# A change to a kernel

A Trainium2 kernel in Tile. Each change is traced through the code before it is run; then its result is given, and at the end why.

## The inputs

From the reference program:

~~~python
D_MODEL = 1024
BATCH = 1
SEQ = 1024
DEPTH = 1
HEAD_DIM = 64
ATTN_GROUPS = ((128, 1), (512, 4), (2048, 16))
N_GROUPS = len(ATTN_GROUPS)
ATTN_HEADS_PER_GROUP = 4
ATTN_GROUP_WIDTH = ATTN_HEADS_PER_GROUP * HEAD_DIM
Q_BLOCK = 128
ROPE_THETA = 10000.0
RWKV_HEADS = 8
RWKV_WIDTH = RWKV_HEADS * HEAD_DIM
DECAY_LORA = 32
ICLR_LORA = 32
GATE_LORA = 96
RWKV_GN_EPS = 64e-5
D_FF = 4 * D_MODEL
PLE_DIM = 256
NORM_EPS = 1e-6
ATTN_QKV_COLS = 3 * N_GROUPS * ATTN_GROUP_WIDTH
RWKV_SPLITS = (RWKV_WIDTH, 2 * RWKV_WIDTH, 3 * RWKV_WIDTH,
               3 * RWKV_WIDTH + DECAY_LORA, 3 * RWKV_WIDTH + DECAY_LORA + ICLR_LORA)
RWKV_COLS = 3 * RWKV_WIDTH + DECAY_LORA + ICLR_LORA + GATE_LORA
GATE_COLS = 2 * D_MODEL
IN_COLS = ATTN_QKV_COLS + RWKV_COLS + GATE_COLS
kernel_name = 'hybrid_dilated_attn_rwkv7_gated_block'
~~~

The reference program's inputs, by name, type and shape:

~~~text
x: float32 [1, 1024, 1024]
p: float32 [1, 1, 1024, 256]
mix_pre_norm: float32 [1, 1024]
w_in: float32 [1, 1024, 6048]
rwkv_mu: float32 [1, 1696]
rwkv_w0: float32 [1, 512]
rwkv_w2: float32 [1, 32, 512]
rwkv_a0: float32 [1, 512]
rwkv_a2: float32 [1, 32, 512]
rwkv_g2: float32 [1, 96, 512]
rwkv_k_k: float32 [1, 512]
rwkv_k_a: float32 [1, 512]
rwkv_r_k: float32 [1, 8, 64]
rwkv_ln_w: float32 [1, 512]
rwkv_ln_b: float32 [1, 512]
w_attn_up: float32 [1, 256, 1024]
w_rwkv_up: float32 [1, 512, 1024]
w_out: float32 [1, 1024, 1024]
mix_post_norm: float32 [1, 1024]
ffn_pre_norm: float32 [1, 1024]
w_ff_in: float32 [1, 1024, 4096]
w_ff_out: float32 [1, 4096, 1024]
ffn_post_norm: float32 [1, 1024]
w_ple: float32 [1, 256, 1024]
w_ple_gate: float32 [1, 1024, 1024]
ple_post_norm: float32 [1, 1024]
~~~

## The kernel

This version passes the check below. Parts that the changes do not touch are left out, as marked.

~~~python
import math
from contextlib import ExitStack
import numpy as np
import concourse.bass as bass
import concourse.tile as tile
from concourse import mybir
from concourse._compat import with_exitstack
F32 = mybir.dt.float32
F32R = mybir.dt.float32r
AF = mybir.ActivationFunctionType
OP = mybir.AluOpType
PSUM = bass.MemoryType.PSUM
DRAM = bass.MemoryType.DRAM
D = 1024
T = 1024
KT = D // 128
HD = 64
DILS = (1, 4, 16)
CH = 64
NCH = T // CH
RW = 512
NU = RW // 128
FF = 4096
EPS = 1e-6
GN_EPS = 64e-5
# ... lines 26 to 33 stand in the diff
@with_exitstack
def layer(ctx: ExitStack, tc: tile.TileContext, x, pT, wz, wup, w_out, wff1, w_ff2, w_ple, w_pleg,
          lora, prm, gains, cst, rope, out):
    nc = tc.nc
    V, S, G, PE, SY = nc.vector, nc.scalar, nc.gpsimd, nc.tensor, nc.sync
    const = ctx.enter_context(tc.tile_pool(name="const", bufs=1))
# ... lines 40 to 47 stand in the diff
    eps = cs[:, C_EPS:C_EPS + 1]
    omu = const.tile([128, 14], F32, name="omu")
    V.tensor_scalar(omu, pr[:, 0:14], -1.0, 1.0, op0=OP.mult, op1=OP.add)
    oka = const.tile([128, NU], F32, name="oka")
    V.tensor_scalar(oka, pr[:, P_KA:P_KA + NU], -1.0, 1.0, op0=OP.mult, op1=OP.add)
# ... lines 53 to 60 stand in the diff
        hi = wpool.tile([128, 1024], F32R, name="wh")
        S.activation(hi[:, :n], raw[:, :n], AF.Copy)
        lo = wpool.tile([128, 1024], F32R, name="wl")
        G.tensor_tensor(lo[:, :n], raw[:, :n], hi[:, :n], OP.subtract)
        return hi, lo
    def mm3(ps, pairs):
        n = len(pairs)
        for i, (ah, al, bh, bl) in enumerate(pairs):
            PE.matmul(ps, ah, bh, start=i == 0, stop=False)
            PE.matmul(ps, ah, bl, start=False, stop=False)
            PE.matmul(ps, al, bh, start=False, stop=i == n - 1)
    def rstd_of(ss, name):
        r = small.tile([128, 1], F32, name=name)
        S.activation(r, ss, AF.Sqrt, bias=eps, scale=1.0 / D)
# ... lines 75 to 84 left out
    psum = ctx.enter_context(tc.tile_pool(name="ps", bufs=1, space=PSUM))
    ust = ExitStack()
    upool = ust.enter_context(tc.tile_pool(name="u", bufs=1, side="right"))
    uT = [[upool.tile([128, KT, 512], F32R, name=f"u{p}{h}") for h in range(2)] for p in "hl"]
    with tc.tile_pool(name="xin", bufs=2) as xp:
        g0 = xp.tile([128, D], F32, name="g0", bufs=1)
        SY.dma_start(g0, gains[0:1, :].to_broadcast([128, D]))
        for i in range(8):
            xt = xp.tile([128, D], F32, name="xt", bufs=3)
            SY.dma_start(xt, x[i * 128:(i + 1) * 128, :])
            jk = xp.tile([128, D], F32, name="jk")
            ss = small.tile([128, 1], F32, name="ss")
            S.activation(jk, xt, AF.Square, accum_out=ss)
            r = rstd_of(ss, "rs")
            V.scalar_tensor_tensor(jk, xt, r, g0, op0=OP.mult, op1=OP.mult)
# ... lines 100 to 122 stand in the diff
        for h in range(2):
            ps = psum.tile([128, 512], F32, name="z", tag="z", bufs=3)
            mm3(ps[:m], [(hi[:, k * 128:k * 128 + m], lo[:, k * 128:k * 128 + m],
                          uT[0][h][:, k, :], uT[1][h][:, k, :]) for k in range(KT)])
            res.append(ps)
        return res
    def shifted(wi, dst, mu, om, m=128):
        ps = zmm(wi, m)
        for h in range(2):
            S.activation(dst[:m, h * 512:(h + 1) * 512], ps[h][:m], AF.Copy, scale=om[:m])
        V.scalar_tensor_tensor(dst[:m, 1:513], ps[0][:m], mu[:m], dst[:m, 1:513],
                               op0=OP.mult, op1=OP.add)
        V.scalar_tensor_tensor(dst[:m, 513:1024], ps[1][:m, 0:511], mu[:m], dst[:m, 513:1024],
                               op0=OP.mult, op1=OP.add)
    gate_n = [0]
    def gates(n):
        for _ in range(n):
            j = gate_n[0]
            if j == 16:
                return
# ... lines 143 to 157 stand in the diff
        for n, nm, pc in ((0, "r", P_MUR), (1, "k", P_MUK), (2, "v", P_MUV)):
            t = rtile([128, T], nm, nm)
            shifted(2 + 3 * w + n, t, pr[:, pc + w:pc + w + 1], omu[:, pc + w:pc + w + 1])
            t3.append(t)
# ... lines 162 to 201 stand in the diff
        S.activation(tmp, k, AF.Square, scale=pc(P_KK))
        S.activation(En, Ep, AF.Exp, scale=DECAY)
# ... lines 204 to 210 stand in the diff
        S.activation(rnf, rnf, AF.Sqrt)
# ... lines 212 to 222 stand in the diff
        V.tensor_tensor(AR[:, :, 64:128], c3(r), c3(Ep), OP.mult)
        G.tensor_tensor(kk, kk, a, OP.mult)
        V.tensor_tensor(BK[:, :, 0:64], c3(kk), c3(En), OP.mult)
# ... lines 226 to 247 stand in the diff
            for i in range(4):
# ... lines 249 to 314 stand in the diff
            zs = small.tile([64, 2, 64], F32, name="zs", bufs=2)
# ... lines 316 to 322 stand in the diff
                for h in range(2):
                    hp = slice(64 * h, 64 * h + 64)
                    PE.matmul(s3[hp, :], BT[:, c, hp], UV[:, c, hp], start=True, stop=True)
            if c % 8 == 0:
# ... lines 327 to 395 stand in the diff
        cosS = rope_sb[:, 0, :]
        sinS = rope_sb[:, 1, :]
        base = 14 + (g * 2 + hp) * 3
# ... lines 399 to 410 stand in the diff
            G.tensor_tensor(sw, sw, sinS, OP.mult)
            V.tensor_tensor(z, z, sw, OP.add)
            qk.append(z)
        q, k = qk
        vt = rtile([128, T], "v", "v")
        ps = zmm(base + 2)
# ... lines 417 to 431 stand in the diff
                sps = [psum.tile([128, 2, 256], F32, name="sc", tag=f"m{h}") for h in range(2)]
            first = b % (L // 128) == 0 if L >= 128 else True
            nk = 1 if first else 2
            msk = bdm if g == 2 else (band[:, 128:256] if first else band)
            n = nk * 128
# ... lines 437 to 440 left out
            for h in range(2):
                hs = slice(64 * h, 64 * h + 64)
# ... lines 443 to 446 left out
            nm = small.tile([128, 2], F32, name="nm")
# ... lines 448 to 451 left out
            tp = psum.tile([128, 4, 128], F32, name="pt", tag=f"s{1 + b % 2}")
# ... lines 453 to 462 left out
            if b % 4 == 0:
                po = psum.tile([128, 4, 128], F32, name="po", tag="s3")
            for h in range(2):
                hs = slice(64 * h, 64 * h + 64)
                for j in range(nk):
                    PE.matmul(po[:, b % 4, hs], P[:, 2 * h + j, :], vk[:, k0 // 128 + j, hs],
                              start=j == 0, stop=j == nk - 1)
# ... lines 470 to 490 stand in the diff
        rw2 = rtile([4, T], "row2", "a")
# ... lines 492 to 511 stand in the diff
        else:
            V.tensor_copy(den, t2)
        wgt.append(wg)
    V.reciprocal(den, den)
    for g in range(3):
        V.tensor_tensor(wgt[g], wgt[g], den, OP.mult)
        cg = reorder(wgt[g], g, 1)
        d = DILS[g]
        for hp in range(2):
# ... lines 521 to 525 left out
            for b in range(2):
# ... lines 527 to 532 left out
                else:
                    dst = OA[hp].rearrange("p (i r) -> p r i", r=d)[:, b * (d // 2):(b + 1) * (d // 2), :]
                    V.tensor_tensor(dst, dst, ps.rearrange("p (r i) -> p r i", i=L), OP.add)
    ust.close()
    mg = ctx.enter_context(tc.tile_pool(name="mg", bufs=1, side="right", reuse_waits="tile"))
    mT = [[mg.tile([128, KT, 512], F32R, name=f"mt{p}{h}", tag=f"mt{p}{h}") for h in range(2)]
          for p in "hl"]
    oaT = []
    for hp in range(2):
        hi = rtile([128, T], "oah", ("r", "Ep")[hp], F32R)
        lo = rtile([128, T], "oal", ("k", "En")[hp], F32R)
        S.activation(hi, OA[hp], AF.Copy)
        V.tensor_tensor(lo, OA[hp], hi, OP.subtract)
        oaT.append((hi, lo))
    orT = []
# ... lines 548 to 559 stand in the diff
    zi = [0]
    def bank(tags=("s1", "s2", "s3")):
        zi[0] += 1
        return psum.tile([128, 512], F32, name="bk", tag=tags[zi[0] % len(tags)])
    def zbank():
        return psum.tile([128, 512], F32, name="z", tag="z", bufs=3)
    for j in range(8):
        hi, lo = wload(wup[j], 768)
        ga = rtile([128, T], "ga", ("a", "tmp")[j % 2])
# ... lines 569 to 572 left out
        for h in range(2):
            hs = slice(h * 512, h * 512 + 512)
# ... lines 575 to 580 left out
            S.activation(mT[0][h][:, j, :], ga[:, hs], AF.Copy)
            V.tensor_tensor(mT[1][h][:, j, :], ga[:, hs], mT[0][h][:, j, :], OP.subtract)
    def load_half(src, kt, c, hi, lo):
        raw = wpool.tile([128, 1024], F32, name="wr")
        r3 = raw.rearrange("p (k c) -> p k c", k=2)
        SY.dma_start(r3, src[kt * 128:(kt + 2) * 128, c * 512:(c + 1) * 512].rearrange(
            "(k p) c -> p k c", p=128))
        S.activation(hi, r3, AF.Copy)
        G.tensor_tensor(lo, r3, hi, OP.subtract)
# ... lines 590 to 604 stand in the diff
        res = []
        for i in range(4):
            load_half(w_out, 2 * i, c, k2(pcs[i]), k2(pcs[4 + i]))
            for k in range(2):
                res.append((k2(pcs[i])[:, k, :], k2(pcs[4 + i])[:, k, :]))
        return res
    full = slice(0, 1024)
    half = (slice(0, 512), slice(512, 1024))
    wo0 = wo_half(0, GA)
    ss0 = const.tile([128, 8], F32, name="ss0")
    y0 = [rtile([128, 2, 512], "y0", t) for t in ("r", "k", "Ep", "En")]
    for i in range(8):
        if i == 1:
            wo1 = wo_half(1, GB)
        h, ts = i // 4, slice((i % 4) * 128, (i % 4) * 128 + 128)
# ... lines 620 to 626 stand in the diff
    SY.dma_start(gm, gains[1:2, :].to_broadcast([128, D]))
    SY.dma_start(gf, gains[2:3, :].to_broadcast([128, D]))
    pc0 = pieces(GA, "f0", F32R)
    fT = [[None, None], [None, None]]
# ... lines 631 to 655 left out
    def ss2(srcs, name, jks):
# ... lines 657 to 659 left out
        ss = small.tile([128, 1], F32, name="ss")
        V.tensor_tensor(ss, sc[:, 0:1], sc[:, 1:2], OP.add)
        return rstd_of(ss, name)
    for i in range(8):
        h, ts = i // 4, slice((i % 4) * 128, (i % 4) * 128 + 128)
        if i == 4:
            for p in range(2):
                fT[p][1] = mg.tile([128, KT, 512], F32R, name=f"f1{p}", tag=f"mt{'hl'[p]}0")
        xt = rtile([128, D], "xt", ("tmp", "Y")[i % 2])
# ... lines 669 to 676 stand in the diff
        r = rstd_of(ss, "rs")
        for c, y in ((1, ps), (0, y0[i // 2][:, i % 2])):
            V.scalar_tensor_tensor(hh[c], y, r, gm[:, half[c]], op0=OP.mult, op1=OP.mult)
            V.tensor_tensor(hh[c], hh[c], xt[:, half[c]], OP.add)
            SY.dma_start(h_scr[i][:, half[c]], hh[c])
        r = ss2(hh, "rs", [xt[:, half[0]], xt[:, half[1]]])
        for c in range(2):
# ... lines 684 to 690 stand in the diff
    w2 = pieces(GB, "w2", F32R)
    w2h, w2l = w2[0:4], w2[4:8]
    NG = FF // 512
    def wsplit(src, outs):
        raw = wpool.tile([128, 1024], F32, name="wr")
        SY.dma_start(raw, src)
        for hi, lo, sl in outs:
# ... lines 698 to 704 stand in the diff
            for h in range(2):
                ps = zbank()
# ... lines 707 to 713 stand in the diff
                V.tensor_tensor(h1[1][:, j, h, :], f2, h1[0][:, j, h, :], OP.subtract)
        for k in range(4):
            wsplit(w_ff2[(4 * g + k) * 128:(4 * g + k + 1) * 128, :], [(w2h[k], w2l[k], full)])
        for i in range(8):
            h, ts = i // 4, slice((i % 4) * 128, (i % 4) * 128 + 128)
            for c in range(2):
                ps = bank()
                mm3(ps, [(h1[0][:, k, h, ts], h1[1][:, k, h, ts], w2h[k][:, half[c]], w2l[k][:, half[c]])
# ... lines 722 to 726 left out
    pg = pieces(GA, "wpg", F32R)
# ... lines 728 to 734 left out
    sgr = mg.tile([128, 4, D], F32, name="sgr", tag="mth1")
    jkr = mg.tile([128, 4, D], F32, name="jkr", tag="mtl1")
    g4 = jkr[:, 0]
    SY.dma_start(g4, gains[4:5, :].to_broadcast([128, D]))
    for k in range(2):
        wsplit(pT[k * 128:(k + 1) * 128, :], [(pTs[0][k], pTs[1][k], full)])
        wsplit(w_ple[k * 128:(k + 1) * 128, :], [(wpe[0][k], wpe[1][k], full)])
    h2T = {}
    def finish(i):
# ... lines 744 to 750 stand in the diff
        hi = wpool.tile([128, KT, 128], F32R, name="wh")
        lo = wpool.tile([128, KT, 128], F32R, name="wl")
        put_T(a, hi, lo, 0)
        h2T[i] = (hi, lo)
    def gate_mm(i):
        hi, lo = h2T[i]
        for c in range(2):
            ps = zbank()
            mm3(ps, [(hi[:, k, :], lo[:, k, :], wpg[0][c][:, k, slice(None)], wpg[1][c][:, k, slice(None)])
# ... lines 760 to 774 left out
        V.scalar_tensor_tensor(sg, sg, r, g4, op0=OP.mult, op1=OP.mult)
# ... lines 776 to 788 left out
def _constants():
# ... lines 790 to 806 left out
    rope = np.empty((3, 2, 128, T), np.float32)
    for g, d in enumerate(DILS):
        order = np.arange(T).reshape(T // d, d).T.reshape(-1)
        rope[g, 0] = np.tile(cos[:, order], (4, 1))
        rope[g, 1] = np.tile(np.concatenate([-sin[:, order], sin[:, order]]), (2, 1))
    return c, rope
def _tiles(w, cols):
    k, n = w.shape[0] // 128, w.shape[1] // 128
    return np.ascontiguousarray(w.reshape(k, 128, n, 128).transpose(2, 1, 0, 3).reshape(n, 128, k * 128))
def _layout(inp):
    g = {k: np.asarray(v) for k, v in inp.items()}
# ... lines 818 to 825 stand in the diff
    for gi in range(3):
        for hp in range(2):
            for n in range(3):
                o = n * 768 + gi * 256 + hp * 128
                parts.append(wa[:, o:o + 128])
    for j in range(8):
        parts.append(wg[:, j * 128:j * 128 + 128])
# ... lines 833 to 843 stand in the diff
        "x": g["x"][0],
        "pT": np.ascontiguousarray(g["p"][0, 0].T),
        "wz": _tiles(np.concatenate(parts, 1), 48),
        "wup": _tiles(np.concatenate([g["w_attn_up"][0], g["w_rwkv_up"][0]], 0), 8),
        "w_out": g["w_out"][0],
        "wff1": _tiles(g["w_ff_in"][0], 32),
# ... lines 850 to 856 stand in the diff
        "cst": cst,
        "rope": rope,
    }
def kernel(**inputs):
# ... lines 861 to 866 left out
    for name in _INS:
        a = np.ascontiguousarray(lay[name])
        arrays[f"in_{name}_dram"] = a
        args.append(nc.dram_tensor(f"in_{name}_dram", a.shape, mybir.dt.from_np(a.dtype),
                                   kind="ExternalInput").ap())
    args.append(nc.dram_tensor("out_0_dram", (T, D), F32, kind="ExternalOutput").ap())
# ... lines 873 to 876 left out
~~~

## The check

Each version is built for the chip and then run in the instruction-level simulator with its race detector on. The run must end, and the outputs must be finite and agree with the reference within bounds. A version can fail by a data race, a semaphore race, a deadlock, NaN or inf, wrong values, a read of memory that it has not written, or a refusal by the build. The simulator fills memory that was never written with NaN and refuses most reads of bytes that still belong to an earlier tile. Tile gives a tile its slot at its first write; tiles of one tag take their slots in the order in which the code first writes them, while other ready work may be reordered; a deadlock over slots is found when the kernel is built.

## Change 1, to the kernel above

~~~diff
--- before.py
+++ after.py
@@ -26,8 +26,8 @@
 DECAY = math.exp(-0.5)
 SCALE = HD ** -0.5
 NEG = -1e30
-C_ID, C_MASK, C_BAND, C_BD, C_BLK, C_RST, C_EPS, C_GN = 0, 128, 256, 512, 640, 642, 706, 707
-N_CST = 708
+C_ID, C_MASK, C_BLK, C_RST, C_EPS, C_GN, C_BAND, C_BD = 0, 128, 256, 258, 322, 323, 324, 580
+N_CS0, N_CST = 324, 708
 P_MUR, P_MUK, P_MUV, P_MUX, P_W0, P_A0, P_KK, P_KA, P_RK, P_LW, P_LB = (
     0, 4, 8, 12, 14, 18, 22, 26, 30, 34, 38)
 N_PRM = 42
@@ -40,8 +40,8 @@
     small = ctx.enter_context(tc.tile_pool(name="small", bufs=4))
     wpool = ctx.enter_context(tc.tile_pool(name="w", bufs=2))
     dram = ctx.enter_context(tc.tile_pool(name="dram", bufs=1, space=DRAM))
-    cs = const.tile([128, N_CST], F32, name="cs")
-    SY.dma_start(cs, cst)
+    cs = const.tile([128, N_CS0], F32, name="cs")
+    SY.dma_start(cs, cst[:, 0:N_CS0])
     pr = const.tile([128, N_PRM], F32, name="pr")
     SY.dma_start(pr, prm)
     ident = cs[:, C_ID:C_ID + 128]
@@ -53,8 +53,8 @@
     o_scr = [dram.tile([128, T], F32, name=f"oscr{w}") for w in range(NU)]
     g_scr = [dram.tile([128, T], F32, name=f"gscr{j}") for j in range(16)]
     h_scr = [dram.tile([128, D], F32, name=f"hscr{i}") for i in range(8)]
-    m_scr = [dram.tile([64, CH // 2, CH // 2], F32, name=f"mscr{w}") for w in range(NU)]
-    t_scr = [dram.tile([3, 32, CH // 2, CH // 2], F32, name=f"tscr{w}") for w in range(NU)]
+    sa_scr = [dram.tile([128, T], F32, name=f"sascr{w}") for w in range(2 * NU)]
+    og_scr = [dram.tile([128, T], F32, name=f"ogscr{w}") for w in range(NU)]
     def wload(src, n=1024):
         raw = wpool.tile([128, 1024], F32, name="wr")
         SY.dma_start(raw[:, :n], src)
@@ -100,23 +100,19 @@
             to_T(jk, psum, f"m{i % 2}", uT[0][i // 4], uT[1][i // 4], i % 4)
     rt = ctx.enter_context(tc.tile_pool(name="rt", bufs=1, reuse_waits="tile"))
     pre = {}
-    for nm, shp in (("BT", [128, NCH, 128]), ("AM0", [128, 2, 4, 128]), ("AM1", [128, 2, 4, 128]),
-                    ("AM2", [128, 2, 4, 128]), ("AM3", [128, 2, 4, 128]), ("xwa", [128, T]),
-                    ("xg", [128, T]), ("AR", [128, NCH, 128]), ("BK", [128, NCH, 128]),
-                    ("UV", [128, NCH, 128]), ("v", [128, T]), ("r", [128, T]), ("k", [128, T]),
-                    ("Ep", [128, T]), ("En", [128, T]), ("a", [128, T]), ("kk", [128, T]),
-                    ("tmp", [128, T]), ("Y", [128, T])):
-        pre[nm] = rt.tile(shp, F32, name=nm, tag=nm, bufs=2 if nm == "v" else 1)
+    for nm, n in (("BT", 2048), ("TA0", 2048), ("TA1", 2048), ("AM", 2048), ("AR0", 2048),
+                  ("AR1", 2048), ("BK", 2048), ("UV", 2048), ("v", 1024), ("r", 1024), ("k", 1024),
+                  ("Ep", 1024), ("En", 1024), ("a", 1024), ("kk", 1024), ("tmp", 1024), ("Y", 1024),
+                  ("gst", 512), ("ex", 512), ("px", 512), ("pg", 512)):
+        pre[nm] = n
+    TAGN = dict(pre)
+    BUFS = {"v": 2, "gst": 2}
     def rtile(shape, name, tag, dt=F32):
-        t = pre.pop(tag, None)
-        if t is not None and list(t.shape) == list(shape):
-            return t
-        return rt.tile(shape, dt, name=name, tag=tag, bufs=2 if tag == "v" else 1)
-    w2a2 = rt.tile([64, RW], F32, name="w2a2")
-    SY.dma_start(w2a2[0:32], lora[0:32])
-    SY.dma_start(w2a2[32:64], lora[32:64])
-    g2 = rt.tile([96, RW], F32, name="g2")
-    SY.dma_start(g2, lora[64:160])
+        n = 1
+        for d in shape[1:]:
+            n *= d
+        assert n <= TAGN[tag], (shape, tag)
+        return rt.tile(shape, dt, name=name, tag=tag, bufs=BUFS.get(tag, 1))
     def zmm(wi, m=128):
         hi, lo = wload(wz[wi])
         res = []
@@ -143,15 +139,57 @@
             gate_n[0] += 1
             ps = zmm(32 + j)
             for h in range(2):
-                st = rt.tile([128, 512], F32, name="gst", bufs=2)
+                st = rtile([128, 512], "gst", "gst")
                 S.activation(st, ps[h], AF.Copy)
                 SY.dma_start(g_scr[j][:, h * 512:(h + 1) * 512], st)
-    xwa = rtile([128, T], "xwa", "xwa")
-    shifted(0, xwa, pr[:, P_MUX:P_MUX + 1], omu[:, P_MUX:P_MUX + 1], 64)
-    S.activation(xwa[0:32], xwa[0:32], AF.Tanh)
-    xg = rtile([128, T], "xg", "xg")
-    shifted(1, xg, pr[:, P_MUX + 1:P_MUX + 2], omu[:, P_MUX + 1:P_MUX + 2], 96)
+    wst = rtile([128, RW], "wst", "ex")
+    SY.dma_start(wst, lora[0:128])
+    wsh = rtile([128, RW], "wsh", "px", F32R)
+    V.tensor_copy(wsh, wst)
+    V.tensor_tensor(wsh[64:96], wst[64:96], wsh[64:96], OP.subtract)
+    a2l = rtile([128, RW], "a2l", "pg", F32R)
+    V.tensor_tensor(a2l[96:128], wst[96:128], wsh[96:128], OP.subtract)
+    g2 = rtile([128, 3, RW], "g2", "BK")
+    g2r = rtile([128, 2, RW], "g2r", "UV", F32R)
+    SY.dma_start(g2[0:96, 0], lora[128:224])
+    V.tensor_copy(g2r[0:96, 0], g2[0:96, 0])
+    V.tensor_tensor(g2r[0:96, 1], g2[0:96, 0], g2r[0:96, 0], OP.subtract)
+    xw = rtile([128, T], "xw", "tmp")
+    shifted(0, xw, pr[:, P_MUX:P_MUX + 1], omu[:, P_MUX:P_MUX + 1])
+    S.activation(xw[0:96], xw[0:96], AF.Tanh)
+    xwh = rtile([128, T], "xwh", "Y", F32R)
+    S.activation(xwh, xw, AF.Copy)
+    V.tensor_tensor(xwh[32:64], xw[32:64], xwh[32:64], OP.subtract)
+    xg = rtile([128, T], "xg", "Ep")
+    shifted(1, xg, pr[:, P_MUX + 1:P_MUX + 2], omu[:, P_MUX + 1:P_MUX + 2])
     S.activation(xg[0:96], xg[0:96], AF.Sigmoid)
+    xgh = rtile([128, T], "xgh", "kk", F32R)
+    xgl = rtile([128, T], "xgl", "BT", F32R)
+    S.activation(xgh, xg, AF.Copy)
+    V.tensor_tensor(xgl[0:96], xg[0:96], xgh[0:96], OP.subtract)
+    V.tensor_tensor(xgh[96:128], xg[96:128], xgh[96:128], OP.subtract)
+    for w in range(NU):
+        sl = slice(w * 128, w * 128 + 128)
+        for n in range(3):
+            dst = (sa_scr[2 * w], sa_scr[2 * w + 1], og_scr[w])[n]
+            for h in range(2):
+                hs = slice(h * 512, h * 512 + 512)
+                ps = psum.tile([128, 512], F32, name="lo", tag=("m0", "m1", "s1")[n])
+                if n == 0:
+                    PE.matmul(ps, wsh[0:96, sl], xwh[0:96, hs], start=True, stop=True)
+                elif n == 1:
+                    PE.matmul(ps, wsh[96:128, sl], xwh[96:128, hs], start=True, stop=False)
+                    PE.matmul(ps, wsh[96:128, sl], xgh[96:128, hs], start=False, stop=False)
+                    PE.matmul(ps, a2l[96:128, sl], xwh[96:128, hs], start=False, stop=True)
+                else:
+                    mm3(ps, [(g2r[0:96, 0, sl], g2r[0:96, 1, sl], xgh[0:96, hs], xgl[0:96, hs])])
+                st = rtile([128, 512], "lst", ("AR1", "TA0", "TA1")[n])
+                if n < 2:
+                    bc = (P_W0, P_A0)[n] + w
+                    S.activation(st, ps, AF.Sigmoid, bias=pr[:, bc:bc + 1])
+                else:
+                    S.activation(st, ps, AF.Copy)
+                SY.dma_start(dst[:, hs], st)
     RKV = {}
     def rkv(w):
         t3 = []
@@ -162,40 +200,37 @@
         RKV[w] = t3
     blk = cs[:, C_BLK:C_BLK + 2]
     mask = cs[:, C_MASK:C_MASK + 128]
-    def head_sums(src, n, name):
-        ps = psum.tile([128, 512], F32, name="hs", tag="m0")
+    rst = cs[:, C_RST:C_RST + 64]
+    def head_sums(src, n, tag):
+        ps = psum.tile([128, 512], F32, name="hs", tag=tag)
         for i in range(n):
             PE.matmul(ps[:, 2 * i:2 * i + 2], src[:, i * 128:(i + 1) * 128], blk, start=True, stop=True)
         return ps
-    def bcast_T(cols, i0, n):
-        ex = rt.tile([128, 4, 2, 64], F32, name="ex", tag="ex", bufs=1)
+    def bcast_T(cols, i0, tag, xtag):
+        ex = rtile([128, 4, 2, 64], "ex", xtag)
         G.tensor_copy(ex.rearrange("p a b c -> p (a b) c"),
-                      cols[:, i0:i0 + n, :].rearrange("p a b -> p (a b)")[:, :, None]
-                      .to_broadcast([128, 2 * n, 64]))
-        ps = psum.tile([128, 512], F32, name="bc", tag="m1")
-        for i in range(n):
+                      cols[:, i0:i0 + 4, :].rearrange("p a b -> p (a b)")[:, :, None]
+                      .to_broadcast([128, 8, 64]))
+        ps = psum.tile([128, 512], F32, name="bc", tag=tag)
+        for i in range(4):
             PE.transpose(ps[:, i * 128:(i + 1) * 128],
                          ex[:, i].rearrange("p b c -> p (b c)"), ident)
         return ps
     SB3 = [const.tile([128, 128], F32, name=f"S{i}") for i in range(3)]
     for t in SB3:
         V.memset(t, 0.0)
-    def rwkv_unit(w):
+    c3 = lambda t: t.rearrange("p (c t) -> p c t", c=NCH)
+    U = {}
+    def elementwise(w):
         r, k, v = RKV[w]
-        sl = slice(w * 128, w * 128 + 128)
         pc = lambda c: pr[:, c + w:c + w + 1]
         En = rtile([128, T], "En", "En")
         Ep = rtile([128, T], "Ep", "Ep")
         a = rtile([128, T], "a", "a")
         kk = rtile([128, T], "kk", "kk")
         tmp = rtile([128, T], "tmp", "tmp")
-        for p0, dst, bc in ((0, En, P_W0), (32, a, P_A0)):
-            for h in range(2):
-                hs = slice(h * 512, h * 512 + 512)
-                ps = psum.tile([128, 512], F32, name="lo", tag=f"m{h}")
-                PE.matmul(ps, w2a2[p0:p0 + 32, sl], xwa[p0:p0 + 32, hs], start=True, stop=True)
-                S.activation(dst[:, hs], ps, AF.Sigmoid, bias=pc(bc))
-        rst = cs[:, C_RST:C_RST + 64]
+        SY.dma_start(En, sa_scr[2 * w])
+        SY.dma_start(a, sa_scr[2 * w + 1])
         for c in range(NCH):
             V.tensor_tensor_scan(Ep[:, c * 64:c * 64 + 64], rst, En[:, c * 64:c * 64 + 64], 0.0,
                                  op0=OP.mult, op1=OP.add)
@@ -204,7 +239,7 @@
         S.activation(Ep, Ep, AF.Exp, scale=-DECAY)
         wc = small.tile([128, NCH], F32, name="wc", bufs=2)
         V.tensor_copy(wc, Ep[:, 63::64])
-        ps = head_sums(tmp, 8, "n2")
+        ps = head_sums(tmp, 8, "m0")
         rn = small.tile([128, 8, 2], F32, name="rn", bufs=2)
         rnf = rn.rearrange("p a b -> p (a b)")
         V.tensor_scalar(rnf, ps[:, 0:16], 1e-24, None, op0=OP.max)
@@ -212,11 +247,10 @@
         V.reciprocal(rnf, rnf)
         for h in range(2):
             hs = slice(h * 512, h * 512 + 512)
-            ps = bcast_T(rn, 4 * h, 4)
+            ps = bcast_T(rn, 4 * h, f"m{h}", "ex")
             V.scalar_tensor_tensor(kk[:, hs], k[:, hs], pc(P_KK), ps, op0=OP.mult, op1=OP.mult)
-        AR = rtile([128, NCH, 128], "AR", "AR")
+        AR = rtile([128, NCH, 128], "AR", f"AR{w % 2}")
         BK = rtile([128, NCH, 128], "BK", "BK")
-        c3 = lambda t: t.rearrange("p (c t) -> p c t", c=NCH)
         V.scalar_tensor_tensor(AR[:, :, 1:64], c3(kk)[:, :, 1:64], -1.0, c3(Ep)[:, :, 0:63],
                                op0=OP.mult, op1=OP.mult)
         V.tensor_scalar(AR[:, :, 0], kk[:, 0::64], -1.0, None, op0=OP.mult)
@@ -226,22 +260,57 @@
         V.tensor_scalar(a, a, pc(P_KA), oka[:, w:w + 1], op0=OP.mult, op1=OP.add)
         G.tensor_tensor(k, k, a, OP.mult)
         V.tensor_tensor(BK[:, :, 64:128], c3(k), c3(En), OP.mult)
-        AM = []
-        for q in range(4):
-            am = rtile([128, 2, 4, 128], "AM", f"AM{q}")
-            AM.append(am)
+        TA = rtile([128, 2, NCH, 64], "TA", f"TA{w % 2}")
+        for g in range(2):
             for h in range(2):
                 hp = slice(64 * h, 64 * h + 64)
-                ps = psum.tile([128, 4, 128], F32, name="A", tag=f"m{h}")
-                for c in range(4):
-                    PE.matmul(ps[:, c, :], BK[hp, 4 * q + c, :], AR[hp, 4 * q + c, :],
+                ps = psum.tile([128, 8, 64], F32, name="A", tag=f"m{h}")
+                for c in range(8):
+                    PE.matmul(ps[:, c, :], BK[hp, 8 * g + c, :], AR[hp, 8 * g + c, 0:64],
                               start=True, stop=True)
-                V.tensor_tensor(am[:, h], ps, mask[:, None, :].to_broadcast([128, 4, 128]), OP.mult)
-            for b in range(2):
-                b0 = 32 * b
-                SY.dma_start(m_scr[w][32 * b + 8 * q:32 * b + 8 * q + 8].rearrange("q s t -> s q t"),
-                             am[b0:b0 + 32, :, :, b0:b0 + 32].rearrange("s h c t -> s (h c) t"))
+                V.tensor_tensor(TA[:, h, 8 * g:8 * g + 8, :], ps,
+                                mask[:, None, 0:64].to_broadcast([128, 8, 64]), OP.mult)
         V.scalar_tensor_tensor(tmp, r, pc(P_RK), k, op0=OP.mult, op1=OP.mult)
+        ps = head_sums(tmp, 8, "m0")
+        bn = small.tile([128, 8, 2], F32, name="bn", bufs=2)
+        V.tensor_copy(bn.rearrange("p a b -> p (a b)"), ps[:, 0:16])
+        U[w] = dict(AR=AR, BK=BK, TA=TA, wc=wc, bn=bn, v=v)
+    def invert(w):
+        TA = U[w]["TA"].rearrange("p h c t -> p (h c) t")
+        Mp = rtile([64, 32, 32], "Mp", "a")
+        X = rtile([64, 32, 32], "X", "kk")
+        pt = rtile([64, 1024], "pt", "tmp")
+        G.memset(X, 0.0)
+        G.memset(X.rearrange("q t p -> q (t p)")[:, 0::33], 1.0)
+        for b in range(2):
+            q = slice(32 * b, 32 * b + 32)
+            V.transpose(Mp[q], TA[q, :, q].rearrange("s q t -> s t q"))
+        for s in range(31):
+            n = 31 - s
+            pv = pt[:, 0:(s + 1) * n].rearrange("q (t p) -> q t p", t=n)
+            V.tensor_tensor(pv, X[:, s:s + 1, 0:s + 1].to_broadcast([64, n, s + 1]),
+                            Mp[:, s + 1:, s:s + 1].to_broadcast([64, n, s + 1]), OP.mult)
+            V.tensor_tensor(X[:, s + 1:, 0:s + 1], X[:, s + 1:, 0:s + 1], pv, OP.add)
+        TQ = rtile([64, 32, 32], "TQ", "Ep")
+        V.transpose(TQ[0:32].rearrange("s q p -> s p q"), X[0:32].rearrange("q t p -> q p t"))
+        for b in range(2):
+            q = slice(32 * b, 32 * b + 32)
+            V.transpose(TA[q, :, q].rearrange("p q t -> p t q"), X[q])
+        for b in range(2):
+            ps = psum.tile([128, 16, 32], F32, name="tq", tag=f"m{b}")
+            for i in range(16):
+                p = 16 * b + i
+                PE.matmul(ps[32:64, i, :], TA[0:32, p, 32:64], TQ[0:32, p, :], start=True, stop=True)
+            V.tensor_copy(TQ[32:64, 16 * b:16 * b + 16, :], ps[32:64])
+        for b in range(2):
+            ps = psum.tile([128, 16, 32], F32, name="tr", tag=f"m{b}")
+            for i in range(16):
+                p = 16 * b + i
+                PE.matmul(ps[0:32, i, :], TQ[32:64, p, :], TA[32:64, p, 32:64], start=True, stop=True)
+            V.tensor_copy(TA[0:32, 16 * b:16 * b + 16, 32:64], ps[0:32])
+    def before_scan(w):
+        d = U[w]
+        v, AR, BK = d["v"], d["AR"], d["BK"]
         UV = rtile([128, NCH, 128], "UV", "UV")
         for b in range(2):
             ps = psum.tile([128, 4, 128], F32, name="vt", tag=f"m{b}")
@@ -249,66 +318,38 @@
                 PE.transpose(ps[:, i, :], v[:, (4 * b + i) * 128:(4 * b + i + 1) * 128], ident)
             S.activation(UV[64:128, 8 * b:8 * b + 8:2, :], ps[0:64], AF.Copy)
             S.activation(UV[64:128, 8 * b + 1:8 * b + 8:2, :], ps[64:128], AF.Copy)
+        AM = rtile([128, 2, NCH, 64], "AM", "AM")
         BT = rtile([128, NCH, 128], "BT", "BT")
-        for b in range(4):
-            ps = psum.tile([128, 4, 128], F32, name="bt", tag=f"m{b % 2}")
-            for i in range(4):
-                PE.transpose(ps[:, i, :], BK[:, 4 * b + i, :], ident)
-            S.activation(BT[:, 4 * b:4 * b + 4, :], ps, AF.Copy)
-        ps = head_sums(tmp, 8, "bn")
-        bn = small.tile([128, 8, 2], F32, name="bn", bufs=2)
-        V.tensor_copy(bn.rearrange("p a b -> p (a b)"), ps[:, 0:16])
+        for g in range(2):
+            for h in range(2):
+                hp = slice(64 * h, 64 * h + 64)
+                ps = psum.tile([128, 8, 64], F32, name="A", tag=f"m{h}")
+                for c in range(8):
+                    PE.matmul(ps[:, c, :], BK[hp, 8 * g + c, :], AR[hp, 8 * g + c, 64:128],
+                              start=True, stop=True)
+                V.tensor_tensor(AM[:, h, 8 * g:8 * g + 8, :], ps,
+                                mask[:, None, 64:128].to_broadcast([128, 8, 64]), OP.mult)
+            for b in range(2 * g, 2 * g + 2):
+                ps = psum.tile([128, 4, 128], F32, name="bt", tag=f"m{b % 2}")
+                for i in range(4):
+                    PE.transpose(ps[:, i, :], BK[:, 4 * b + i, :], ident)
+                S.activation(BT[:, 4 * b:4 * b + 4, :], ps, AF.Copy)
         for h in range(2):
             hs = slice(h * 512, h * 512 + 512)
-            ps = bcast_T(bn, 4 * h, 4)
+            ps = bcast_T(d["bn"], 4 * h, f"m{h}", "ex")
             V.tensor_tensor(v[:, hs], v[:, hs], ps, OP.mult)
-        Mp = rtile([64, 32, 32], "Mp", "a")
-        SY.dma_start(Mp, m_scr[w])
-        X = rtile([64, 32, 32], "X", "kk")
-        V.memset(X, 0.0)
-        V.memset(X.rearrange("q s t -> q (s t)")[:, 0::33], 1.0)
-        pt = rtile([64, 1024], "pt", "tmp")
-        for s in range(31):
-            n = 31 - s
-            pv = pt[:, 0:(s + 1) * n].rearrange("q (s t) -> q s t", t=n)
-            V.tensor_tensor(pv, X[:, 0:s + 1, s:s + 1].to_broadcast([64, s + 1, n]),
-                            Mp[:, s:s + 1, s + 1:].to_broadcast([64, s + 1, n]), OP.mult)
-            V.tensor_tensor(X[:, 0:s + 1, s + 1:], X[:, 0:s + 1, s + 1:], pv, OP.add)
-        V.tensor_copy(pt[0:32].rearrange("q (s t) -> q s t", t=32),
-                      X[0:32].rearrange("q s t -> q t s"))
-        SY.dma_start(t_scr[w][0:2].rearrange("b q s t -> (b q) s t"), X)
-        SY.dma_start(t_scr[w][2], pt[0:32].rearrange("q (s t) -> q s t", t=32))
-        TQ = rtile([64, 32, 32], "TQ", "Ep")
-        SY.dma_start(TQ[0:32], t_scr[w][2].rearrange("q s t -> s q t"))
-        for b in range(2):
-            b0 = 32 * b
-            for q in range(4):
-                SY.dma_start(AM[q][b0:b0 + 32, :, :, b0:b0 + 32].rearrange("s h c t -> s (h c) t"),
-                             t_scr[w][b, 8 * q:8 * q + 8].rearrange("q s t -> s q t"))
-        for b in range(2):
-            ps = psum.tile([128, 16, 32], F32, name="tq", tag=f"m{b}")
-            for i in range(16):
-                p = 16 * b + i
-                PE.matmul(ps[32:64, i, :], AM[p // 8][0:32, (p % 8) // 4, p % 4, 32:64],
-                          TQ[0:32, p, :], start=True, stop=True)
-            V.tensor_copy(TQ[32:64, 16 * b:16 * b + 16, :], ps[32:64])
-        for b in range(2):
-            ps = psum.tile([128, 16, 32], F32, name="tr", tag=f"m{b}")
-            for i in range(16):
-                p = 16 * b + i
-                PE.matmul(ps[0:32, i, :], TQ[32:64, p, :],
-                          AM[p // 8][32:64, (p % 8) // 4, p % 4, 32:64], start=True, stop=True)
-            for q in range(2):
-                V.tensor_copy(AM[2 * b + q][0:32, :, :, 32:64].rearrange("s h c t -> s (h c) t"),
-                              ps[0:32, 8 * q:8 * q + 8, :])
+        d.update(UV=UV, AM=AM, BT=BT)
+    def scan(w):
+        d = U[w]
+        AR, TA, AM, BT, UV, wc = d["AR"], d["TA"], d["AM"], d["BT"], d["UV"], d["wc"]
         Y = rtile([128, T], "Y", "Y")
+        d["Y"] = Y
         St = None
         yps = None
         for c in range(NCH):
-            am = AM[c // 4][:, :, c % 4]
             z = psum.tile([64, 2, 64], F32, name="zz", tag="s1")
             for h in range(2):
-                PE.matmul(z[:, h, :], am[64:128, h, 0:64], UV[64:128, c, 64 * h:64 * h + 64],
+                PE.matmul(z[:, h, :], TA[64:128, h, c, :], UV[64:128, c, 64 * h:64 * h + 64],
                           start=h == 0, stop=c == 0 and h == 1)
             if c:
                 PE.matmul(z.rearrange("p h v -> p (h v)"), AR[:, c, 0:64], St, start=False, stop=True)
@@ -316,7 +357,7 @@
             V.tensor_copy(zs, z)
             u = psum.tile([64, 2, 64], F32, name="uu", tag="s2")
             for h in range(2):
-                PE.matmul(u[:, h, :], am[0:64, h, 0:64], zs[:, h, :], start=True, stop=True)
+                PE.matmul(u[:, h, :], TA[0:64, h, c, :], zs[:, h, :], start=True, stop=True)
             V.tensor_copy(UV[0:64, c, :], u.rearrange("p h v -> p (h v)"))
             if c < NCH - 1:
                 s3 = psum.tile([128, 64], F32, name="s3", tag="s1")
@@ -327,69 +368,86 @@
                 yps = psum.tile([128, 8, 64], F32, name="yy", tag="s3")
             for h in range(2):
                 hp = slice(64 * h, 64 * h + 64)
-                PE.matmul(yps[hp, c % 8, :], UV[:, c, hp], am[:, h, 64:128], start=True, stop=c == 0)
+                PE.matmul(yps[hp, c % 8, :], UV[:, c, hp], AM[:, h, c, :], start=True, stop=c == 0)
             if c:
                 PE.matmul(yps[:, c % 8, :], St, AR[:, c, 64:128], start=False, stop=True)
             if c < NCH - 1:
                 Sn = SB3[(w * NCH + c) % 3]
+                if c:
+                    sw = small.tile([128, 128], F32, name="sw", bufs=1)
+                    S.activation(sw, St, AF.Copy, scale=wc[:, c:c + 1])
                 for h in range(2):
                     hp = slice(64 * h, 64 * h + 64)
                     wcc = wc[hp, c:c + 1]
                     if c:
-                        if h == 0:
-                            sw = small.tile([128, 64], F32, name="sw", bufs=2)
-                        G.tensor_scalar(sw[hp], St[hp, hp], wcc, None, op0=OP.mult)
-                        V.scalar_tensor_tensor(Sn[hp, hp], s3[hp], wcc, sw[hp], op0=OP.mult, op1=OP.add)
+                        V.scalar_tensor_tensor(Sn[hp, hp], s3[hp], wcc, sw[hp, hp],
+                                               op0=OP.mult, op1=OP.add)
                     else:
                         V.tensor_scalar(Sn[hp, hp], s3[hp], wcc, None, op0=OP.mult)
                 St = Sn
             if c % 8 == 7:
                 S.activation(Y[:, (c // 8) * 512:(c // 8) * 512 + 512],
                              yps.rearrange("p c t -> p (c t)"), AF.Copy)
-        post(w, Y, v, sl)
-    def post(w, Y, bv, sl):
+    def post(w):
+        Y, bv = U[w]["Y"], U[w]["v"]
         pc = lambda c: pr[:, c + w:c + w + 1]
         for h in range(2):
             hs = slice(h * 512, h * 512 + 512)
             y = Y[:, hs]
-            ps = head_sums(y, 4, "mean")
-            mc = small.tile([128, 4, 2], F32, name="mc")
+            gg = rtile([128, 512], "gg", "pg")
+            SY.dma_start(gg, og_scr[w][:, hs])
+            ps = head_sums(y, 4, "s1")
+            mc = small.tile([128, 4, 2], F32, name="mc", bufs=2)
             V.tensor_scalar(mc.rearrange("p a b -> p (a b)"), ps[:, 0:8], 1.0 / HD, None, op0=OP.mult)
-            ps = bcast_T(mc, 0, 4)
+            ps = bcast_T(mc, 0, "s2", "px")
             V.tensor_tensor(y, y, ps, OP.subtract)
-            sq = rt.tile([128, 512], F32, name="sq")
+            sq = rtile([128, 512], "sq", "px")
             S.activation(sq, y, AF.Square)
-            ps = head_sums(sq, 4, "var")
-            vc = small.tile([128, 4, 2], F32, name="vc")
+            ps = head_sums(sq, 4, "s1")
+            vc = small.tile([128, 4, 2], F32, name="vc", bufs=2)
             vf = vc.rearrange("p a b -> p (a b)")
             S.activation(vf, ps[:, 0:8], AF.Sqrt, bias=cs[:, C_GN:C_GN + 1], scale=1.0 / HD)
             V.reciprocal(vf, vf)
-            ps = bcast_T(vc, 0, 4)
+            ps = bcast_T(vc, 0, "s2", "px")
             V.scalar_tensor_tensor(y, y, pc(P_LW), ps, op0=OP.mult, op1=OP.mult)
             V.scalar_tensor_tensor(y, y, pc(P_LB), bv[:, hs], op0=OP.add, op1=OP.add)
-            ps = psum.tile([128, 512], F32, name="gg", tag="m1")
-            PE.matmul(ps, g2[:, sl], xg[0:96, hs], start=True, stop=True)
-            V.tensor_tensor(y, y, ps, OP.mult)
+            G.tensor_tensor(y, y, gg, OP.mult)
         SY.dma_start(o_scr[w], Y)
     rkv(0)
+    elementwise(0)
+    invert(0)
+    rkv(1)
+    gates(2)
     for w in range(NU):
-        rwkv_unit(w)
+        before_scan(w)
         if w + 1 < NU:
-            rkv(w + 1)
-        gates((4, 3, 3, 6)[w])
-    band = cs[:, C_BAND:C_BAND + 256]
-    bdm = cs[:, C_BD:C_BD + 128]
-    OA = [rt.tile([128, T], F32, name=f"OA{hp}", tag=("xwa", "xg")[hp]) for hp in range(2)]
-    O_tags = ("AM0", "AM1", "AM2", "AM3")
-    OB = rtile([128, 2, 8, 128], "OB", "BT")
+            elementwise(w + 1)
+            invert(w + 1)
+        with tc.high_priority():
+            scan(w)
+        if w + 2 < NU:
+            rkv(w + 2)
+        gates((2, 2, 4, 4)[w])
+        post(w)
+    amask = rtile([128, N_CST - N_CS0], "amask", "ex")
+    SY.dma_start(amask, cst[:, N_CS0:])
+    st_ = rtile([128, 512], "ast", "px")
+    sti = [0]
+    def stat():
+        i = sti[0]
+        sti[0] += 1
+        return st_[:, 32 * i:32 * i + 32].rearrange("p (a b) -> p a b", b=4)
+    band = amask[:, C_BAND - N_CS0:C_BAND - N_CS0 + 256]
+    bdm = amask[:, C_BD - N_CS0:C_BD - N_CS0 + 128]
+    oa2 = rtile([128, 2, T], "OA", "AM")
+    OA = [oa2[:, 0], oa2[:, 1]]
+    OGT = [rtile([128, 2, 8, 128], "OG", t) for t in ("BT", "TA0", "TA1")]
     SB = rtile([128, 4, 2, 256], "SB", "BK")
     PB = rtile([128, 4, 4, 128], "PB", "UV")
     ring = [0, 0]
     OG = {}
-    mcol, dcol = {}, {}
-    for g in range(3):
-        mcol[g] = const.tile([128, 8, 4], F32, name=f"mcol{g}")
-        dcol[g] = const.tile([128, 8, 4], F32, name=f"dcol{g}")
+    mcol = [stat() for g in range(3)]
+    dcol = [stat() for g in range(3)]
     def attn_unit(g, hp, par):
         d = DILS[g]
         L = T // d
@@ -399,12 +457,12 @@
         qk = []
         for n in range(2):
             tag = (("r", "Ep"), ("k", "En"))[n][par]
-            z = rt.tile([128, T], F32, name="qk", tag=tag)
+            z = rtile([128, T], "qk", tag)
             ps = zmm(base + n)
             for h in range(2):
                 S.activation(z.rearrange("p (r i) -> p i r", r=d)[:, h * (L // 2):(h + 1) * (L // 2), :],
                              ps[h].rearrange("p (i r) -> p i r", r=d), AF.Copy)
-            sw = rt.tile([128, T], F32, name="sw", tag=("a", "kk")[n])
+            sw = rtile([128, T], "sw", ("a", "kk")[n])
             for b in range(4):
                 SY.dma_start(sw[32 * b:32 * b + 32], z[32 * (b ^ 1):32 * (b ^ 1) + 32])
             V.tensor_tensor(z, z, cosS, OP.mult)
@@ -417,15 +475,13 @@
         for h in range(2):
             S.activation(vt.rearrange("p (r i) -> p i r", r=d)[:, h * (L // 2):(h + 1) * (L // 2), :],
                          ps[h].rearrange("p (i r) -> p i r", r=d), AF.Copy)
-        vk = rt.tile([128, 8, 128], F32, name="vk", tag=("tmp", "Y")[par])
+        vk = rtile([128, 8, 128], "vk", ("tmp", "Y")[par])
         for b in range(2):
             ps = psum.tile([128, 4, 128], F32, name="av", tag=f"m{b}")
             for i in range(4):
                 PE.transpose(ps[:, i, :], vt[:, (4 * b + i) * 128:(4 * b + i + 1) * 128], ident)
             S.activation(vk[:, 4 * b:4 * b + 4, :], ps, AF.Copy)
-        gi = g * 2 + hp
-        o = (OB[:, gi] if gi < 2 else
-             rt.tile([128, 8, 128], F32, name="og", tag=O_tags[gi - 2]))
+        o = OGT[g][:, hp]
         OG[g, hp] = o
         for b in range(8):
             if b % 2 == 0:
@@ -470,21 +526,22 @@
             if b % 4 == 3:
                 S.activation(o[:, b - 3:b + 1, :], po, AF.Copy)
     for g in range(3):
-        rope_sb = rtile([128, 2, T], "rope", "AR")
+        rope_sb = rtile([128, 2, T], "rope", f"AR{g % 2}")
         SY.dma_start(rope_sb, rope[g].rearrange("a p t -> p a t"))
         for hp in range(2):
             attn_unit(g, hp, hp)
+    gates(16)
     def reorder(src, g, to_group):
         if g == 0:
             return src
         d = DILS[g]
-        row = rt.tile([4, T], F32, name="row", tag=("tmp", "Y")[to_group])
+        row = rtile([4, T], "row", ("tmp", "Y")[to_group])
         for b in range(2):
             ps = psum.tile([4, 512], F32, name="rw", tag=f"m{b}")
             for i in range(4):
                 PE.transpose(ps[:, i * 128:(i + 1) * 128], src[:, 4 * b + i, :], ident)
             V.tensor_copy(row[:, b * 512:(b + 1) * 512], ps)
-        dst = small.tile([128, 8, 4], F32, name="ro", bufs=8)
+        dst = mcol[g] if to_group else stat()
         ps = psum.tile([128, 32], F32, name="rc", tag="m0")
         rg = row.rearrange("p (r i) -> p i r", r=d) if not to_group else row.rearrange(
             "p (i r) -> p r i", r=d)
@@ -492,20 +549,21 @@
         V.tensor_copy(rw2.rearrange("p (x y) -> p x y", y=rg.shape[2]), rg)
         for i in range(8):
             PE.transpose(ps[:, 4 * i:4 * i + 4], rw2[:, i * 128:(i + 1) * 128], ident[0:4, 0:4])
-        V.tensor_copy(dst.rearrange("p a b -> p (a b)"), ps)
+        V.tensor_copy(dst, ps.rearrange("p (a b) -> p a b", b=4))
         return dst
     mt = [reorder(mcol[g], g, 0) for g in range(3)]
     dt = [reorder(dcol[g], g, 0) for g in range(3)]
-    M = small.tile([128, 8, 4], F32, name="M", bufs=1)
+    M = stat()
     V.tensor_tensor(M, mt[0], mt[1], OP.max)
     V.tensor_tensor(M, M, mt[2], OP.max)
-    den = small.tile([128, 8, 4], F32, name="den", bufs=1)
+    den = stat()
     wgt = []
+    T2 = stat()
     for g in range(3):
-        wg = small.tile([128, 8, 4], F32, name=f"wg{g}", bufs=1)
+        wg = stat()
         V.tensor_tensor(wg, mt[g], M, OP.subtract)
         S.activation(wg, wg, AF.Exp, scale=SCALE)
-        t2 = small.tile([128, 8, 4], F32, name="t2", bufs=2)
+        t2 = T2
         V.tensor_tensor(t2, wg, dt[g], OP.mult)
         if g:
             V.tensor_tensor(den, den, t2, OP.add)
@@ -548,12 +606,8 @@
     for w in range(NU):
         raw = wpool.tile([128, 1024], F32, name="wr")
         SY.dma_start(raw, o_scr[w])
-        if w == 1:
-            hi = rtile([128, T], "orh", "v", F32R)
-            lo = rtile([128, T], "orl", "v", F32R)
-        else:
-            hl = rtile([128, 2, T], "orw", {0: "AR", 2: "BK", 3: "UV"}[w], F32R)
-            hi, lo = hl[:, 0], hl[:, 1]
+        hl = rtile([128, 2, T], "orw", ("AR0", "AR1", "BK", "UV")[w], F32R)
+        hi, lo = hl[:, 0], hl[:, 1]
         S.activation(hi, raw, AF.Copy)
         G.tensor_tensor(lo, raw, hi, OP.subtract)
         orT.append((hi, lo))
@@ -590,15 +644,15 @@
     def pieces(tags, name, dt):
         out_ = []
         for tag in tags:
-            if tag in ("BT", "AR", "BK", "UV"):
+            if TAGN[tag] == 2048:
                 t = rtile([128, 2, 1024], name, tag, dt)
                 out_ += [t[:, 0], t[:, 1]]
             else:
                 out_.append(rtile([128, 1024], name, tag, dt))
         return out_
-    GA = ("BT", "AM0", "AM1", "AM2", "AM3", "xwa", "xg")
-    GB = ("AR", "BK", "UV", "v", "v")
-    GC = ("r", "k", "Ep", "En", "a", "kk", "tmp", "Y")
+    GA = ("BT", "TA0", "TA1", "AM")
+    GB = ("AR0", "AR1", "BK", "UV")
+    GC = ("r", "k", "Ep", "En", "a", "kk", "v", "v")
     k2 = lambda t: t.rearrange("p (k c) -> p k c", k=2)
     def wo_half(c, tags):
         pcs = pieces(tags, f"wo{c}", F32R)
@@ -620,7 +674,7 @@
         ps = zbank()
         mm3(ps, [(mT[0][h][:, k, ts], mT[1][h][:, k, ts], wo0[k][0], wo0[k][1]) for k in range(KT)])
         V.tensor_copy(y0[i // 2][:, i % 2], ps)
-        jk = rt.tile([128, 512], F32, name="jk", tag="gst", bufs=2)
+        jk = rtile([128, 512], "jk", "gst")
         S.activation(jk, y0[i // 2][:, i % 2], AF.Square, accum_out=ss0[:, i:i + 1])
     gm = rtile([128, D], "gm", "a")
     gf = rtile([128, D], "gf", "kk")
@@ -669,8 +723,8 @@
         SY.dma_start(xt, x[i * 128:(i + 1) * 128, :])
         ps = zbank()
         mm3(ps, [(mT[0][h][:, k, ts], mT[1][h][:, k, ts], wo1[k][0], wo1[k][1]) for k in range(KT)])
-        hh = [rt.tile([128, 512], F32, name="hh", tag=(("w2a2", "g2"), ("ex", "sq"))[i % 2][c])
-              for c in range(2)]
+        ht = rtile([128, 2, 512], "hh", "v")
+        hh = [ht[:, 0], ht[:, 1]]
         ss = small.tile([128, 1], F32, name="ss")
         S.activation(hh[1], ps, AF.Square, accum_out=ss)
         V.tensor_tensor(ss, ss, ss0[:, i:i + 1], OP.add)
@@ -684,7 +738,8 @@
             V.scalar_tensor_tensor(hh[c], hh[c], r, gf[:, half[c]], op0=OP.mult, op1=OP.mult)
         put_T(hh, fT[0][h], fT[1][h], i % 4)
     acc = pieces(GC, "acc", F32)
-    g3 = [rt.tile([128, 512], F32, name="g3", tag=t) for t in ("w2a2", "g2")]
+    g3t = rtile([128, 2, 512], "g3", "tmp")
+    g3 = [g3t[:, 0], g3t[:, 1]]
     for c in range(2):
         SY.dma_start(g3[c], gains[3:4, half[c]].to_broadcast([128, 512]))
     h1 = [mg.tile([128, 4, 2, 512], F32R, name=f"h1{p}", tag=f"mt{'hl'[p]}1") for p in range(2)]
@@ -698,7 +753,7 @@
             S.activation(hi, raw[:, sl], AF.Copy)
             G.tensor_tensor(lo, raw[:, sl], hi, OP.subtract)
     def tmp2(name):
-        return rt.tile([128, 512], F32, name=name, tag="gst", bufs=2)
+        return rtile([128, 512], name, "gst")
     for g in range(NG):
         for j in range(4):
             hi, lo = wload(wff1[4 * g + j])
@@ -707,7 +762,7 @@
                 mm3(ps, [(hi[:, k * 128:(k + 1) * 128], lo[:, k * 128:(k + 1) * 128],
                           fT[0][h][:, k, slice(None)], fT[1][h][:, k, slice(None)]) for k in range(KT)])
                 f1 = tmp2("f1")
-                f2 = rt.tile([128, 512], F32, name="f2", tag=("ex", "sq")[h])
+                f2 = rtile([128, 512], "f2", ("ex", "px")[h])
                 S.activation(f1, ps, AF.Relu)
                 V.tensor_tensor(f2, f1, f1, OP.mult)
                 S.activation(h1[0][:, j, h, :], f2, AF.Copy)
@@ -744,7 +799,7 @@
         a = [acc[i][:, half[0]], acc[i][:, half[1]]]
         r = ss2(a, "rs", [tmp2("j0"), tmp2("j1")])
         for c in range(2):
-            hl = rt.tile([128, 512], F32, name="hl", tag=("ex", "sq")[c])
+            hl = rtile([128, 512], "hl", ("ex", "px")[c])
             SY.dma_start(hl, h_scr[i][:, half[c]])
             V.scalar_tensor_tensor(a[c], a[c], r, g3[c], op0=OP.mult, op1=OP.mult)
             V.tensor_tensor(a[c], a[c], hl, OP.add)
@@ -818,8 +873,8 @@
     w = g["w_in"][0]
     A, R = 3 * 768, 1696
     wa, wr, wg = w[:, :A], w[:, A:A + R], w[:, A + R:]
-    z = np.zeros((D, 64), w.dtype)
-    parts = [wr[:, 1536:1600], z, wr[:, 1600:1696], z[:, :32]]
+    xw, xa = wr[:, 1536:1568], wr[:, 1568:1600]
+    parts = [xw, xw, xw, xa, wr[:, 1600:1696], xa]
     for u in range(NU):
         for n in range(3):
             parts.append(wr[:, n * RW + u * 128:n * RW + u * 128 + 128])
@@ -833,11 +888,11 @@
         parts.append(wg[:, D + j * 128:D + j * 128 + 128])
     cst, rope = _constants()
     mu = g["rwkv_mu"][0]
-    pad = np.zeros(64, mu.dtype)
+    mw, ma = mu[1536:1568], mu[1568:1600]
     c4 = lambda v: v.reshape(NU, 128).T
     prm = [c4(mu[0:512]), c4(mu[512:1024]), c4(mu[1024:1536]),
-           np.concatenate([mu[1536:1600], pad])[:, None],
-           np.concatenate([mu[1600:1696], pad[:32]])[:, None]]
+           np.concatenate([mw, mw, mw, ma])[:, None],
+           np.concatenate([mu[1600:1696], ma])[:, None]]
     for n in ("rwkv_w0", "rwkv_a0", "rwkv_k_k", "rwkv_k_a", "rwkv_r_k", "rwkv_ln_w", "rwkv_ln_b"):
         prm.append(c4(g[n][0].reshape(RW)))
     return {
@@ -850,7 +905,7 @@
         "w_ff2": g["w_ff_out"][0],
         "w_ple": g["w_ple"][0],
         "w_pleg": g["w_ple_gate"][0],
-        "lora": np.concatenate([g["rwkv_w2"][0], g["rwkv_a2"][0], g["rwkv_g2"][0]], 0),
+        "lora": np.concatenate([g["rwkv_w2"][0]] * 3 + [g["rwkv_a2"][0], g["rwkv_g2"][0]], 0),
         "prm": np.ascontiguousarray(np.concatenate(prm, 1)),
         "gains": np.concatenate([g[n] for n in ("mix_pre_norm", "mix_post_norm", "ffn_pre_norm",
                                                 "ffn_post_norm", "ple_post_norm")], 0),
~~~

### Trace

1. The hunks in order.
- Constants: band and diagonal mask move to the tail of `cst`; `cs` has 324 columns.
- DRAM: `sa_scr`, `og_scr` replace `m_scr`, `t_scr`.
- `pre`/`rtile`: sizes per tag, always `rt.tile`; tags AM0-3, xwa, xg, AR, w2a2, g2, sq go; TA0, TA1, AM, AR0, AR1, px, pg come.
- LoRA prologue: split F32R products, banks m0, m1, s1, results to DRAM.
- `rwkv_unit` becomes `elementwise`, `invert`, `before_scan`, `scan`, `post`; the inverse uses vector transposes instead of DRAM trips.
- Loop: `rkv(w + 2)` stands before `post(w)`; `scan` has high priority.
- Attention: `amask` on ex, `stat()` slices on px, OA on AM, OGT on BT/TA0/TA1.
- Tail: GA, GB, GC, `hh`, `g3`, `f2`, `hl` get new tags.
- Layout: repeated w and a columns, `lora` of 224 rows.

2. Constants. `blk` is 256:258, `rst` 258:322, eps 322, GN 323, all inside 324. `amask` takes 324:708, 384 columns; band is its 0:256 and bdm its 256:384. The body of `_constants` is left out.

3. Is the LoRA split arithmetically complete? `lora[0:128]` is w2 three times (96 rows) plus a2 (32). After `V.tensor_tensor(wsh[64:96], ...)`, wsh bands are hi, hi, lo, and a2 hi at 96. The columns `[xw, xw, xw, xa]` give xwh bands hi, lo, hi and xa hi. K=96 therefore sums hi·hi + hi·lo + lo·hi. For n=1, `xgh[96:128]` holds the low part of xa, since `xg` ends with xa and its sigmoid covers only 0:96. The three products are again hi·hi, hi·lo, lo·hi. `a2l[96:128]` is the only part written and the only part read. For n=2, `g2r[0:96]` and `xgl[0:96]` are written before use. `prm` repeats mu in the same order.

4. Are operands at partition 96 legal? The lhsT and rhs both start at 96 with 32 rows. The Trainium skill's TensorE page admits tile starts 0/32/64/96. All three n=1 products share that row tile, so no two row tiles meet in bank m1.

5. Do the new vector transposes place elements correctly? Each works on 32×32 blocks, as the VectorE page states. `V.transpose(Mp[q], TA[q, :, q].rearrange("s q t -> s t q"))`: block t holds s by chain and becomes chain by s, so Mp[chain, t, s] = M[s, t]. X is indexed [chain, t, p].
- s=0: n=31, pv is 31×1, `X[:, 1:, 0:1] += X[:, 0, 0]*Mp[:, 1:, 0]`.
- s=15: n=16, pv 16×16=256 of 1024.
- s=30: n=1, pv 1×31.
This is the removed recurrence with both indices swapped. TQ's transpose gives TQ[t, q, p] = X[q, t, p], which the old DRAM trip gave. The write back gives TA[p, q, t] = X[q, t, p]. The off-diagonal block `TA[0:32, p, 32:64]` is untouched until the `tr` copy, after `tq` has read it. Starts match: 0 with 0, 32 with 32.

6. X is initialised by `G.memset(X, 0.0)` and then `0::33`, elements 0 to 1023 by 33, 32 of them. TQ[32:64] is written by the `tq` copy before `tr` reads it. No unwritten read is left here.

7. Can the `v` slots deadlock? `v` has two slots. In trip 0, v0 and v1 are live and `rkv(2)` asks for a third before `post(0)` reads v0. The write of v2 waits for v0's release. Meanwhile its two z banks stay full; z has three, so `gates` can pass through one bank at a time. `post(0)` needs Y, v0, pg, px, s1, s2 and SBUF scratch, none of which follows v2 or z. It can run ahead, v0 is freed, and v2 proceeds. Trip 1 repeats this with v1; trips 2 and 3 have no `rkv`. There is no cycle, and the engine order that Tile picks follows readiness.

8. Other lifetimes across the loop. `elementwise(w+1)` writes AR{(w+1)%2} and TA of the same parity while `scan(w)` reads the other parity. BK is rewritten only after `before_scan(w)`. r and k of w+2 follow `elementwise(w+1)`. wc and bn have two buffers, and w+2 is written after `scan(w)`. Y is single: `scan(w+1)`'s first copy waits for `post(w)`, which does not need that scan. High priority does not reverse the order of tiles on s1.

9. Scan state. `S.activation(sw, St, AF.Copy, scale=wc[:, c:c + 1])` reads all of St; SB3 was zeroed whole and only diagonal blocks are written later. At c=1, Sn = s3·wc + St·wc, as before. At c=0 no `sw` is read; at c=15 no update runs. `sw[hp, hp]` lines up with `Sn[hp, hp]`.

10. `stat()` capacity: 512/32 = 16 slices. mcol 3, dcol 3, reorders of g=1,2 for mt and dt 4, M 1, den 1, T2 1, wg 3: exactly 16. `reorder(..., 1)` reuses mcol[1] and mcol[2], last read by the first reorder and the max. Gates: 2+2+2+4+4 = 14, and `gates(16)` does the last two.

11. Tail tags. GA and GB each give eight pieces from four 2048 tags; GC gives six plus two v slots. `hh` uses v before `acc` does. g3 sits in tmp, outside GC. orT's AR0, AR1, BK, UV are read before `wo1` takes them. Lines 521-532 and 728-734 are left out; no verdict is drawn from them.

12. Space, per partition. rt: 8·2048 + 2·1024 + 8·1024 + 2·512 + 3·512 = 29184 words = 116736 bytes. u: 65536. w: 24576. const: cs 1312, pr 192, omu 64, oka 32, SB3 1536, ss0 32 = 3168. Sum 210016, against about 212,800, leaving about 2,800. Printed `small` tiles: zs 1024, sw 512, wc, rn, bn 128 each, mc and vc 64 each, rs, ss, nm, sc about 128 each: near 2560. About 250 bytes remain for the unprinted ones. Against the passing version the change is +6144 − 1536 − 768 − 1024 − 896 − 128 = +1792. No excess is shown by printed lines, though the margin is thin.

13. PSUM: z 3, m0, m1, s1, s2, s3 make 8 banks; no new tag appears. GpSimd's new operands (`X`, `y`, `gg`, `ex`) are all SBUF.

14. Weighing. No printed line leads to a failure. The riskiest new access is the write of v2 ahead of `post(0)`'s read of v0, closed by `post` taking only s1, s2, px, pg and SBUF scratch. Next stand the tight space and the transposes with permuted patterns. The forecast is a pass, with a build refusal as the main alternative.

Verdict before the run: it passes the check (chance of passing: 75 in 100).

### Result

The version passed the check.

## Why change 1 passed

A near version produced NaN or inf:

~~~text
NonfiniteError: gscr14_92 has 131072 nan elements, 100%
~~~

From that version to this one:

~~~diff
--- before.py
+++ after.py
@@ -531,4 +531,5 @@
         for hp in range(2):
             attn_unit(g, hp, hp)
+    gates(16)
     def reorder(src, g, to_group):
         if g == 0:
~~~

Each of the 16 `g_scr` tiles is filled only inside `gates(n)`, whose index `j = gate_n[0]` advances one column per pass and stops at `j == 16`. The old schedule `(4, 3, 3, 6)` summed to 16. This version calls `gates(2)` before the loop and `gates((2, 2, 4, 4)[w])` inside it: 2+2+2+4+4 = 14, so columns 14 and 15 remain. The `gates(16)` after the attention loop runs two more passes and returns at 16.

The near version differs only by lacking that line. Its message names `gscr14`, with 131072 NaN elements, 100%. 131072 is 128 × 1024, the whole `[128, T]` tile, and 14 is the first index the counts leave out. The deciding rule is the check's own: memory never written is filled with NaN. The reading lines are left out, likely the loads of `ga` in the `for j in range(8)` loop. `gscr15` is unwritten by the same count; the message names only the first.

On a chip. No chip run of this version is shown, and a pass in the simulator leaves that open.

The trace in hindsight. The forecast was right. Step 10 decided it: it counted 2+2+2+4+4 = 14 and closed the gap with `gates(16)`, though step 14 did not rank this among the risks. One clause of step 10 is false: the max reads `mt[1]` and `mt[2]`, which for g=1 and 2 are `stat()` slices of their own, so in the printed lines `mcol[1]` and `mcol[2]` are last read by the first reorder alone; their reuse is safe all the same. Recounted, the 16 `stat()` slices, the 116736 bytes of `rt`, the total of 210016 and the growth of 1792 all hold. The pass settles the thin space in step 12 and the third `v` tile in step 7, which rested on Tile running `post(0)` ahead of blocked work. Steps 2, 11 and 12 rested partly on left-out lines.

To carry over. When a change reschedules work that is handed out in portions, add up the portions over every call and compare the sum with the number of buffers read later.
